# A change to a kernel

A Trainium2 kernel in raw Bass. Each change is traced through the code before it is run; then its result is given, and at the end why.

## The inputs

From the reference program:

~~~python
D_MODEL = 1024
BATCH = 1
SEQ = 256
DEPTH = 1
DEC_BATCH = 8
DEC_SEQ = 4
PAST_LEN = 1024
PAGE_SIZE = 128
NSA_HEADS = 8
NSA_KV_HEADS = 2
NSA_GROUP = NSA_HEADS // NSA_KV_HEADS
NSA_DH = 64
CMP_BLOCK = 32
CMP_STRIDE = 16
CMP_HIDDEN = 128
SLC_BLOCK = 64
SLC_TOPK = 16
WINDOW = 512
Q_BLOCK = 128
HG_HEADS = 4
HG_DK = 128
HG_DV = 128
HG_CHUNK = 64
N_EXPERTS = 32
TOP_K = 4
D_EXPERT = D_MODEL
SWIGLU_LIMIT = 7.0
SWIGLU_ALPHA = 1.702
EPS = 1e-6
NEG_INF = -1e30
FORCE_SCORE = 1e4
Q_W = NSA_HEADS * NSA_DH
KV_W = NSA_KV_HEADS * NSA_DH
NSA_GATE_W = 3 * NSA_HEADS
HG_QK_W = HG_HEADS * HG_DK
HG_V_W = HG_HEADS * HG_DV
SPLIT_SIZES = (Q_W, KV_W, KV_W, KV_W, KV_W, KV_W, KV_W, NSA_GATE_W, HG_QK_W, HG_QK_W, HG_V_W, HG_V_W, D_MODEL, D_MODEL)
IN_W = sum(SPLIT_SIZES)
kernel_name = 'nsa_hgrn2_gated_moe_decode_step'
~~~

The reference program's inputs, by name, type and shape:

~~~text
x_prompt: float32 [1, 256, 1024]
x_sample: float32 [8, 4, 1024]
c_prompt: float32 [1, 1024]
c_sample: float32 [8, 1024]
cache_cmp: float32 [1, 80, 128, 2, 2, 64]
cache_sel: float32 [1, 80, 128, 2, 2, 64]
state_win: float32 [1, 8, 512, 2, 2, 64]
state_hgrn: float32 [1, 8, 4, 128, 128]
page_table: int32 [8, 8]
w_ada: float32 [1, 1024, 6144]
b_ada: float32 [1, 6144]
norm_mix_pre: float32 [1, 1024]
norm_mix_post: float32 [1, 1024]
norm_ffn_pre: float32 [1, 1024]
norm_ffn_post: float32 [1, 1024]
w_in: float32 [1, 1024, 5400]
cmp_pe: float32 [1, 2, 32, 64]
cmp_w1: float32 [1, 2, 2048, 128]
cmp_w2: float32 [1, 2, 128, 64]
hg_lb_logits: float32 [2, 512]
hg_norm: float32 [1, 128]
w_branch_a: float32 [1, 512, 1024]
w_branch_b: float32 [1, 512, 1024]
w_out: float32 [1, 1024, 1024]
w_router: float32 [1, 1024, 32]
b_router: float32 [1, 32]
w_up: float32 [1, 32, 1024, 2048]
b_up: float32 [1, 32, 2048]
w_down: float32 [1, 32, 1024, 1024]
b_down: float32 [1, 32, 1024]
~~~

## The kernel

This version passes the check below. Parts that the changes do not touch are left out, as marked.

~~~python
from contextlib import ExitStack
import numpy as np
import concourse.bass as bass
from concourse import mybir
F32 = mybir.dt.float32
I32 = mybir.dt.int32
U32 = mybir.dt.uint32
ALU = mybir.AluOpType
ACT = mybir.ActivationFunctionType
AX = mybir.AxisListType.X
P = 128
D = 1024
KD = D // P
TP, NB, TS = 256, 8, 4
NS = NB * TS
PAST, PAGE = 1024, 128
NPG = PAST // PAGE
G, R, DH, H = 2, 4, 64, 8
WIN = 512
NCMP = PAST // 16 - 1
NCMP_P = TP // 16 - 1
# ... lines 22 to 26 left out
for _n, _w in (("q", 512), ("kc", 128), ("vc", 128), ("ks", 128), ("vs", 128), ("kw", 128), ("vw", 128), ("gn", 24),
               ("hq", 512), ("hf", 512), ("hi", 512), ("hg", 512), ("ga", 1024), ("gb", 1024)):
    OFF[_n] = IN_W
    IN_W += _w
ZW = OFF["ga"]
NZ = -(-ZW // 512)
# ... lines 33 to 38 left out
SEL_W = PAST + NS
# ... lines 40 to 45 left out
def _put(name, a):
    t = np.zeros((P, a.shape[1]), np.float32)
    t[:a.shape[0]] = a
    CONSTS[name] = (sum(x.shape[1] for x in _cat), a.shape[1])
    _cat.append(t)
def const_table():
    _cat.clear()
    p = np.arange(P)
    _put("ident", np.eye(P))
    _put("pages", (p[:, None] == (p // 16)[None, :]) * 1.0)
    _put("p16", (p % 16)[:, None])
    _put("tri", (p[:, None] <= p[None, :]) * 1.0)
    _put("stri", (p[:, None] < p[None, :]) * 1.0)
    dist = P + p[:, None] - np.arange(2 * P)[None, :]
    _put("nd", np.where(dist >= 0, -dist, FAR))
    for i in range(2):
        dist = i * P + p[:, None] - (16 * np.arange(16)[None, :] + 31)
        _put(f"ndc{i}", np.where(dist >= 0, -dist, FAR))
    _put("rowv", np.stack([(p >= 31) * 1.0, np.ones(P)], 1))
# ... lines 65 to 70 stand in the diff
    _put("slot1", np.broadcast_to(np.arange(1, SLOT + 1), (P, SLOT)))
    _put("chunk0", np.broadcast_to(SLOT * np.arange(NCHUNK) - 1, (P, NCHUNK)))
    rb, rr, rt = p // 16, (p // 4) % 4, p % 4
    _put("rdiag", (rr[:, None] == np.arange(4)[None, :]) * 1.0)
    _put("expand", (np.arange(NS)[:, None] == (rb * TS + rt)[None, :]) * 1.0)
    _put("gsum", ((rb[:, None] == rb[None, :]) & (rt[:, None] == rt[None, :])) * 1.0)
    _put("slope", np.stack([2.0 ** -(g * R + rr + 1.0) for g in range(G)], 1))
    qpos = PAST + rt
    nb, nt = np.arange(NS) // TS, np.arange(NS) % TS
    new = np.where((nb[None, :] == rb[:, None]) & (nt[None, :] <= rt[:, None]),
                   -(rt[:, None] - nt[None, :]).astype(np.float64), FAR)
    at = np.arange(PAST)
    _put("ndsel", np.concatenate([-(qpos[:, None] - (8 * (at % P) + at // P)[None, :]), new], 1))
    at = np.arange(WIN)
    d = qpos[:, None] - (PAST - WIN + 4 * (at % P) + at // P)[None, :]
    _put("ndwin", np.concatenate([np.where(d < WIN, -d, FAR), new], 1))
    _put("ndcs", -(qpos[:, None] - (16 * np.arange(64)[None, :] + 31)))
    return np.concatenate(_cat, 1).astype(np.float32)
# ... lines 89 to 102 stand in the diff
RING_AT = {s: n for n, s in enumerate(RING)}
def slab_at(i):
    return i % 3
# ... lines 106 to 108 left out
UNITS = [(i, branch, g) for i in range(2) for branch in range(3) for g in range(G)]
# ... lines 110 to 114 left out
        before = [s for s in after_ if s in todo]
# ... lines 116 to 157 left out
        for half in range(2):
# ... lines 159 to 166 left out
        for n, (s, (engine, us, before)) in enumerate(todo.items()):
# ... lines 168 to 173 left out
        engine, us, _ = todo.pop(s)
# ... lines 175 to 180 left out
def build(nc, A, O):
    with ExitStack() as ctx:
        arena_w = 53200
        arena = ctx.enter_context(nc.sbuf_tensor("arena", [P, arena_w], F32))
        banks = [ctx.enter_context(nc.psum_tensor(f"bank{i}", [P, 512], F32)) for i in range(8)]
        sems = {}
        def S(name):
            name = STEP_OF[name][0] if name in STEP_OF else name
            if name not in sems:
                sems[name] = ctx.enter_context(nc.semaphore(name))
            return sems[name]
        def after(eng, name):
            eng.wait_ge(S(name), STEP_OF[name][1])
        place = {"at": 0}
        def take(n, *shape):
            a = place["at"]
            place["at"] = a + n
            assert place["at"] <= arena_w, place["at"]
            return view(a, n, *shape)
        def view(a, n, *shape):
            v = arena[:, a:a + n]
            if len(shape) == 2:
                v = v.rearrange("p (a b) -> p a b", b=shape[1])
            elif len(shape) == 3:
                v = v.rearrange("p (a b c) -> p a b c", b=shape[1], c=shape[2])
            elif len(shape) == 4:
                v = v.rearrange("p (a b c d) -> p a b c d", b=shape[1], c=shape[2], d=shape[3])
            return v
        ctab = take(CONST.shape[1])
        def C(name, rows=P, r0=0):
            o, w = CONSTS[name]
            return ctab[r0:r0 + rows, o:o + w]
        ident = C("ident")
        x_at = place["at"]
        x = take(3 * D, 3, D)
        mod = take(8 * P, 8, P)
        mod0 = take(4 * P, 4, P)
        gate_rows = take(2 * D, 2, D)
        mod_rows_at = place["at"]
        mod_rows = take(4 * D, 2, 2, D)
        ones = take(P)
        wr = take(KD * E, KD, E)
        br = take(E)
# ... lines 224 to 230 stand in the diff
        sm = {"at": 0}
        def tiny(n):
            a = sm["at"]
# ... lines 234 to 241 left out
        sg_gate = tiny(3 * 24).rearrange("p (a b) -> p a b", b=24)
# ... lines 243 to 248 left out
        pconst = tiny(2)
# ... lines 250 to 260 left out
        z = take(3 * ZW, 3, ZW)
        gates = take(2 * KD * (TP + NS), NGATE, TP + NS)
# ... lines 263 to 271 left out
        bada = view(misc, 8 * P, 8, P)
# ... lines 273 to 276 left out
        peT = view(misc + 10 * P + KD * 32 + 4 * P, 32)
        prow = view(misc + 10 * P + KD * 32 + 4 * P + 64, 2 * P, 2, P)
        raw_at = arena_w - 4096
# ... lines 280 to 286 stand in the diff
        sel_raw = [view(slab0 + 4096 * ((b // 2 + 1) % 3) + 2048 * (b % 2) if b < 6 else gates_at + 2048 * (b - 6), 2048, 8, 256)
                   for b in range(NB)]
        sSs_at = kept + 2048
        sSs = view(sSs_at, 2 * SEL_W, 2, SEL_W)
        pTs_at = sSs_at + 2 * SEL_W
# ... lines 292 to 297 stand in the diff
        h_rows = mod.rearrange("p a b -> p (a b)")
        dram = {}
        def internal(name, shape):
# ... lines 301 to 318 left out
        NC_ALL = NB * NCMP + NCMP_P
        gate_at = x_at + 3 * D + 12 * P
        kcT = view(gate_at, 520)
        vcb = view(gate_at + 520, 9 * P, 9, P)
        w2 = view(gate_at + 520 + 9 * P, 2 * DH, 2, DH)
        w1 = view(mod_rows_at, 4 * D, 32, P)
# ... lines 325 to 342 left out
        gl = ftake(3 * 512, 3, 512)
        lb = mod0.rearrange("p a b -> p (a b)")
# ... lines 345 to 393 left out
        bias = view(mod_rows_at, 2 * D)
# ... lines 395 to 410 left out
        def _(sp):
            sp.dma_start(ctab[:, 0:FIRST], A["const"][:, 0:FIRST]).then_inc(S("ld_const0"), 16)
            sp.dma_start(pt8[0:NPG], A["page_table"].rearrange("b n -> n b"), allow_slow_non_contiguous=True).then_inc(S("ld_pt8"), 16)
# ... lines 414 to 421 left out
            for v in range(2):
                sp.dma_start(w1[DH * v:DH * v + DH], A["cmp_w1"][0, v].rearrange("(s d) h -> d s h", d=DH)).then_inc(S("ld_w1"), 16)
# ... lines 424 to 438 left out
            for j in range(4):
                src = A["b_ada"][0].rearrange("(n j c) -> j n c", j=4, c=P)[j, 4:12]
                sp.dma_start(bada[32 * j:32 * j + 32], src.unsqueeze(0).broadcast_to([32, 8, P])).then_inc(S("ld_bada"), 16)
# ... lines 442 to 454 left out
            sp.wait_ge(S("mod_v"), 12)
            sp.dma_start(arena[:, kept:kept + 2 * 1024].rearrange("p (b c) -> p b c", b=2),
                         A["state_win"][0, 6:8].rearrange("b (p s) k g d -> p b (s k g d)", s=4)).then_inc(S("ld_win2"), 16)
            sp.wait_ge(S("zin_a"), NZ)
            sp.wait_ge(S("zin_v"), NZ)
# ... lines 460 to 472 left out
            sp.dma_start(lb, A["hg_lb_logits"][0:1].broadcast_to([P, 512])).then_inc(S("ld_hg"), 16)
# ... lines 474 to 565 left out
        def _(pe):
# ... lines 567 to 569 left out
            mm(banks[6][:, 0:NB], C("pages", NPG), pt_f[0:NPG], start=True, stop=True).then_inc(S("idx_ps"), 1)
# ... lines 571 to 573 left out
            last.then_inc(S("sct_ps"), 1)
            pe.wait_ge(S("ld_pe"), 48)
            nc.tensor.transpose(banks[4][:, 0:32], pe_rows[0:32], ident[0:32, 0:32])
            nc.tensor.transpose(banks[4][:, 64:88], brow[0:24], ident[0:24, 0:24]).then_inc(S("peT_ps"), 1)
# ... lines 578 to 599 left out
            def position_terms():
                after(pe, "peT")
                pe.wait_ge(S("hT"), 3)
                for s in range(32):
                    for v in range(2):
                        half = slice(DH * v, DH * v + DH)
                        last = mm(banks[6 + v][0:1, 0:P], peT[half, s:s + 1], w1[half, s], start=s == 0, stop=s == 31)
                last.then_inc(S("prow_ps"), 1)
# ... lines 608 to 610 left out
                last.then_inc(S("pconst_ps"), 1)
            def convolve(g):
                for s in range(32):
                    for v in range(2):
                        half = slice(DH * v, DH * v + DH)
                        src = kvT[half, g, s % 16].rearrange("p (b c) -> p b c", c=64)[:, :, s // 16:s // 16 + NCMP]
                        last = mm(banks[2 * g + v][:, 0:NB * NCMP], w1[half, s], src, start=s == 0, stop=s == 31)
# ... lines 618 to 624 stand in the diff
                for k in range(KD):
                    for j in range(4):
                        last = mm(bank[32 * j:32 * j + 32, 0:P], scT[:, k], slabs[slab_at(i)][:, k, P * j:P * j + P],
                                  start=k == 0, stop=k == KD - 1)
                last.then_inc(S("slab_used"), 1)
            for q in range(4):
                pe.wait_ge(S(f"pair_out{q}"), NB)
            pe.wait_ge(S("ld_w1"), 48)
            convolve(0)
            after(pe, "peT")
# ... lines 635 to 647 stand in the diff
                for g in range(2):
                    last = mm(banks[4 + b // 4][0:NCMP, P * (b % 4) + DH * g:P * (b % 4) + DH * g + DH],
                              geT[:, 1, g, NCMP * b:NCMP * b + NCMP], w2[:, 1], start=True, stop=True)
            last.then_inc(S("comp_ps"), 1)
            def sample_inputs():
                pe.wait_ge(S("zin_a"), 3)
                pe.wait_ge(S("zin_v"), 3)
                pe.wait_ge(S("mod_v"), 11)
# ... lines 656 to 659 left out
                last.then_inc(S("sq_ps"), 1)
                pe.wait_ge(S("mod_v"), 12)
# ... lines 662 to 664 left out
                last.then_inc(S("own_ps"), 1)
            def compressed_scores():
                after(pe, "sq")
                after(pe, "own_T")
                for g in range(G):
                    for b in range(NB):
                        mm(banks[7 * g][32 * (b // 2):32 * (b // 2) + 32, 0:NCMP], qb(g, b),
                           kcT[DH * g:DH * g + DH, NCMP * b:NCMP * b + NCMP], start=b % 2 == 0, stop=b % 2 == 1)
                for g in range(G):
                    last = mm(banks[7 * g][:, 320:320 + 2 * NS], qf[DH * g:DH * g + DH].rearrange("p b r t -> p (b r t)"),
                              knT[DH * g:DH * g + DH].rearrange("p n t -> p (n t)"), start=True, stop=True)
                after(pe, "sg_gate")
                mm(banks[0][:, 400:424], C("expand", NS), sg_gate[0:NS, 2], start=True, stop=True).then_inc(S("score_ps"), 1)
                pe.wait_ge(S("zin_a"), NZ - 1)
# ... lines 679 to 686 stand in the diff
                for g in range(2):
                    mm(banks[4][DH * g:DH * g + DH, 160:160 + NCMP_P], w2[:, 0], geTo[:, 0, g, 0:NCMP_P], start=True, stop=True)
                for g in range(2):
                    last = mm(banks[5][0:NCMP_P, 160 + DH * g:160 + DH * g + DH], geTo[:, 1, g, 0:NCMP_P], w2[:, 1],
                              start=True, stop=True)
                last.then_inc(S("own_comp"), 1)
            def importance():
                after(pe, "imp")
                pe.wait_ge(S("zin_a"), NZ)
                pe.wait_ge(S("zin_v"), NZ)
                mm(banks[2][:, 0:32], C("gsum"), imp, start=True, stop=True).then_inc(S("imp_ps"), 1)
            qb = lambda g, b: qz[DH * g:DH * g + DH, 32 * b:32 * b + 32]
            four = lambda b: slice(32 * (b // 2), 32 * (b // 2) + 32)
            def to_ring(what, n):
# ... lines 701 to 705 left out
                else:
                    pe.wait_ge(S("zin_v"), NZ - 1)
                    pe.wait_ge(S("zin_a"), NZ - 1)
                return banks[6 + at % 2]
            def window_keys(b):
                pe.wait_ge(S("ld_win" if b < 6 else "ld_win2"), 16)
                bank = to_ring("win", b)
                for s in range(4):
                    last = nc.tensor.transpose(bank[:, P * s:P * s + P], win_raw[b][:, s, 0:P], ident)
                last.then_inc(S("tr_ps"), 1)
            def window_scores(b):
                pe.wait_ge(S("tr"), RING_AT["win", b] + 1)
                if b == 0:
                    pe.wait_ge(S("zin_a"), NZ)
                    pe.wait_ge(S("zin_v"), NZ)
                for g in range(G):
                    last = mm(banks[1 + 2 * g][four(b), :], qb(g, b), kTb[b % 2][DH * g:DH * g + DH, 0:512],
                              start=b % 2 == 0, stop=b % 2 == 1)
                last.then_inc(S("score_b"), 1)
            def selected_keys(b):
                pe.wait_ge(S(f"ld_raw{b}" if b < 4 else f"ld_sel{b}"), 48 if b < 4 else 16)
                for half in range(2):
                    bank = to_ring("sel", 2 * b + half)
# ... lines 729 to 731 left out
            def selected_scores(b):
                pe.wait_ge(S("tr"), RING_AT["sel", 2 * b + 1] + 1)
                if b == 0:
                    pe.wait_ge(S("scores_in"), 1)
                    after(pe, "own_a")
                for c in range(2):
                    for g in range(G):
                        last = mm(banks[2 - g + 2 * c][four(b), :], qb(g, b), kTb[b % 2][DH * g:DH * g + DH, 512 * c:512 * c + 512],
                                  start=b % 2 == 0, stop=b % 2 == 1)
                last.then_inc(S("score_b"), 1)
            def probs_T(what, n, done):
                pe.wait_ge(S("probs"), done)
                bank = to_ring(what, n)
                src, w, tiles = {"cmp": (sSc, NCMP, 1), "win_p": (sSw, WIN_W, 5), "sel_p": (sSs, SEL_W, 9)}[what]
                for t in range(2 * n, min(2 * n + 2, tiles)):
                    c = min(P, w - P * t)
                    for g in range(G):
                        last = nc.tensor.transpose(bank[0:c, 256 * (t % 2) + P * g:256 * (t % 2) + P * g + P],
# ... lines 750 to 752 left out
            def compressed_values():
                pe.wait_ge(S("tr"), RING_AT["cmp", 0] + 1)
                after(pe, "own_v")
                for b in range(NB):
                    last = mm(out_of(b), pTs[0:NCMP, 0, b], vcb[0:NCMP, b], start=True, stop=False)
# ... lines 758 to 766 left out
                            last = mm(out_of(b), pTs[0:NS, t, b], zc(2, new, P), start=False, stop=what == "sel_p")
                if 2 * n + 1 >= tiles:
                    last.then_inc(S("pv_ps"), 1)
# ... lines 770 to 776 stand in the diff
                    if n == 11:
                        sample_inputs()
                    continue
# ... lines 780 to 786 left out
                def columns(k, c, w):
                    if n == 0:
                        return slab[:, k].rearrange("p (g r d) -> p r g d", g=G, r=R)[:, c // P:(c + w) // P]
# ... lines 790 to 797 left out
                        wj = min(P, w - P * j)
                        last = mm(b2[32 * j:32 * j + 32, 0:wj], hT[:, k, 2 * P:2 * P + NS], columns(k, P * j, wj),
                                  start=first, stop=final)
# ... lines 801 to 810 stand in the diff
            window_scores(1)
            window_keys(3)
            compressed_values()
# ... lines 814 to 831 left out
            pe.wait_ge(S("zin_a"), NZ)
            pe.wait_ge(S("zin_v"), NZ)
            for i in range(2):
                bank = to_ring("pq", 2 * i)
                for r in range(R):
                    last = nc.tensor.transpose(bank[:, P * r:P * r + P], z[:, i, P * r:P * r + P], ident)
                last.then_inc(S("tr_ps"), 1)
                bank = to_ring("pq", 2 * i + 1)
                for n, name in enumerate(("ks", "kw")):
                    last = nc.tensor.transpose(bank[:, P * n:P * n + P], zc(i, name, P), ident)
# ... lines 842 to 989 left out
            for n in range(8):
                h, half = n // 2, n % 2
# ... lines 992 to 1038 left out
            last.then_inc(S("lg_ps"), 1)
# ... lines 1040 to 1049 left out
            last.then_inc(S("cnt_ps"), 1)
            after(pe, "nch")
            mm(banks[4][:, 0:E], nchT[0:E], C("stri", E)[:, 0:E], start=True, stop=True)
            mm(banks[4][:, E:2 * E], nchT[0:E], C("tri", E)[:, 0:E], start=True, stop=True).then_inc(S("base_ps"), 1)
# ... lines 1054 to 1110 left out
        def _(act):
            fn = nc.scalar.activation
            act.wait_ge(S("ld_c"), 32)
            after(act, "zeroed")
            fn(sc32[0:1 + NB], c9[0:1 + NB], ACT.Silu).then_inc(S("silu_c"), 1)
            def root_mean_square(i, seq):
                r = ROWS[i]
                act.wait_ge(S("ss"), seq + 1)
                fn(rt_[0:r, i:i + 1], ss[0:r, i:i + 1], ACT.Sqrt, bias=eps_t[0:r], scale=1.0 / D).then_inc(S("rms"), 1)
# ... lines 1120 to 1126 left out
            for b in range(NB):
                for q in (0, 2):
                    act.wait_ge(S("pair_ps"), 4 * b + q + 1)
                    nc.scalar.copy(tokens_of(b, q, 0), groups_of(banks[q], 0))
                    nc.scalar.copy(tokens_of(b, q, 1), groups_of(banks[q], 1)).then_inc(S(f"pair_out{q}"), 1)
# ... lines 1132 to 1135 left out
            after(act, "pconst")
            for g in range(G):
                act.wait_ge(S("pre_ps"), g + 1)
                for v in range(2):
                    fn(geT[:, v, g, 0:NB * NCMP], banks[2 * g + v][:, 0:NB * NCMP], ACT.Gelu_apprx_tanh, bias=pconst[:, v:v + 1]
                       ).then_inc(S("gelu"), 1)
            after(act, "comp_ps")
            nc.scalar.copy(kcT[:, 0:NB * NCMP], banks[7][:, 0:NB * NCMP]).then_inc(S("comp_a"), 1)
            def exps(src, width, groups, seq):
                act.wait_ge(S("s_max"), seq)
                for g in groups:
                    last = fn(src[:, g, 0:width], src[:, g, 0:width], ACT.Exp, bias=sa_max[:, g:g + 1], accum_out=sa_sum[:, g:g + 1])
                last.then_inc(S("s_exp"), 1)
            def in_place(name, w, func, done):
                act.wait_ge(S("zin_v"), done)
                act.wait_ge(S("zin_a"), done)
                o = OFF[name]
                fn(z[:, 0:2, o:o + w], z[:, 0:2, o:o + w], func)
                return fn(z[0:NS, 2, o:o + w], z[0:NS, 2, o:o + w], func)
            for n in range(NZ):
                w = min(512, ZW - 512 * n)
                b0, b1, b2 = (banks[1 + 3 * (n % 2) + v] for v in range(3))
                act.wait_ge(S("slab_used"), SLABS.index(("w", n)) + 1)
                last = nc.scalar.copy(z[:, 0, 512 * n:512 * n + w], b0[:, 0:w])
                for j in range(0, -(-w // P), 2):
                    wj = min(P, w - P * j)
                    last = nc.scalar.copy(z[0:32, 2, 512 * n + P * j:512 * n + P * j + wj], b2[32 * j:32 * j + 32, 0:wj])
                last.then_inc(S("zin_a"), 1)
                if n == 3:
                    act.wait_ge(S("zin_v"), 3)
                    act.wait_ge(S("zin_a"), 3)
                    fn(sg_gate[:, 0:2], z[:, 0:2, OFF["gn"]:OFF["gn"] + 24], ACT.Sigmoid)
                    fn(sg_gate[0:NS, 2], zc(2, "gn", 24), ACT.Sigmoid).then_inc(S("sg_gate"), 1)
                if n == 5:
# ... lines 1170 to 1182 stand in the diff
                return banks[6 + at % 2]
            def keys_out(what, b, half):
                bank = from_ring(what, b if what == "win" else 2 * b + half)
# ... lines 1186 to 1188 left out
                nc.scalar.copy(kTb[b % 2][:, 512 * half:512 * half + 512], bank[:]).then_inc(S("tr"), 1)
            def probs_out(what, n, used):
                bank = from_ring(what, n)
                if used:
                    act.wait_ge(S("pv_ps"), used)
                rows, last_rows, tiles = {"cmp": (P, NCMP, 1), "win_p": (P, NS, 5), "sel_p": (P, NS, 9)}[what]
                for t in range(2 * n, min(2 * n + 2, tiles)):
                    c = last_rows if t == tiles - 1 else rows
                    last = nc.scalar.copy(pTs[0:c, t].rearrange("p b (g c) -> p g b c", g=G),
                                          bank[0:c, 256 * (t % 2):256 * (t % 2) + 256].rearrange("p (g b c) -> p g b c", g=G, b=NB))
# ... lines 1199 to 1204 stand in the diff
            for b in range(2):
                keys_out("sel", b, 0)
                keys_out("sel", b, 1)
# ... lines 1208 to 1214 left out
            fn(lb, lb, ACT.Sigmoid).then_inc(S("lb"), 1)
# ... lines 1216 to 1218 left out
            for i in range(2):
                bank = from_ring("pq", 2 * i)
                fn(qT[:, :, P * i:P * i + P], bank[:].rearrange("p (r t) -> p r t", r=R), ACT.Copy, scale=0.125).then_inc(S("tr"), 1)
                bank = from_ring("pq", 2 * i + 1)
                nc.scalar.copy(kT[:, :, P * i:P * i + P], bank[:, 0:256].rearrange("p (n t) -> p n t", n=2)).then_inc(S("tr"), 1)
# ... lines 1224 to 1228 left out
            nc.scalar.copy(o_ev[:, 0], banks[0][:, 0:P]).then_inc(S("oS"), 1)
            for n in range(2):
                bank = from_ring("out", n)
                for g in range(G):
                    last = nc.scalar.copy(onT[DH * g:DH * g + DH, :, 256 + 16 * n:272 + 16 * n].rearrange("p r (b t) -> p r b t", t=TS),
                                          bank[DH * g:DH * g + DH, 0:P].rearrange("p (b g r t) -> p g r b t", b=4, g=G, r=R)[:, g])
                last.then_inc(S("tr"), 1)
            def exps_of(u):
                i, branch, g = UNITS[u]
                width = P * (i + 1) if branch else NCMP_P
                act.wait_ge(S("p_max"), u + 1)
                for r in range(R):
                    at = R * (u % 2) + r
                    last = fn(sP[u % 2][:, r, 0:width], sP[u % 2][:, r, 0:width], ACT.Exp, bias=pr_max[:, at:at + 1],
                              accum_out=pr_sum[:, at:at + 1])
                last.then_inc(S("p_exp"), 1)
            def probs_T_out(u, t):
# ... lines 1246 to 1249 left out
                nc.scalar.copy(pTp[u % 2][0:n, t], banks[2][0:n, :].rearrange("p (r t) -> p r t", r=R)).then_inc(S("ppT"), 1)
# ... lines 1251 to 1257 left out
            fn(gl[0:NS, 2], zc(2, "hf", 512), ACT.Ln).then_inc(S("gl"), 1)
# ... lines 1259 to 1268 left out
            def hgrn_inputs_out(i):
# ... lines 1270 to 1276 left out
                nc.scalar.copy(hkT, banks[6][:].rearrange("p (h t) -> p h t", h=HH)).then_inc(S("hg_cp"), 1)
                act.wait_ge(S("hg_cp"), i + 1)
                fn(ebT, bT, ACT.Exp).then_inc(S("ebT"), 1)
            def hgrn_decays(i, h):
                act.wait_ge(S("hd"), HH * i + h + 1)
                fn(dks[h % 2], dks[h % 2], ACT.Exp)
                fn(dqs[h % 2], dqs[h % 2], ACT.Exp).then_inc(S("he"), 1)
            def hgrn_end_decays(i):
                act.wait_ge(S("kd_d"), i + 1)
                fn(dks[0][:, 0:4], dks[0][:, 0:4], ACT.Exp).then_inc(S("kd_e"), 1)
            def hgrn_keys_out(i):
                act.wait_ge(S("kh_ps"), i + 1)
                nc.scalar.copy(kh, banks[6][:]).then_inc(S("kh"), 1)
            def hgrn_result_out(i):
# ... lines 1291 to 1293 left out
                nc.scalar.copy(oh, banks[5][:].rearrange("p (h v) -> p h v", h=HH)).then_inc(S("oh_cp"), 1)
            def gates_out(j):
                act.wait_ge(S("gate_ps"), j + 1)
                nc.scalar.copy(gates[:, j], banks[7][:, 0:TP + NS]).then_inc(S("gate_out"), 1)
# ... lines 1298 to 1311 left out
            fn(sb_[:, 5], sb_[:, 0], ACT.Exp, scale=-1.0).then_inc(S("ebT"), 1)
            act.wait_ge(S("kd_d"), 3)
            fn(sb_[:, 6], sb_[:, 6], ACT.Exp).then_inc(S("kd_e"), 1)
            act.wait_ge(S("kh_ps"), 3)
            nc.scalar.copy(kh_s[0:NS], banks[6][0:NS, :]).then_inc(S("kh"), 1)
            act.wait_ge(S("gate_out"), NGATE)
            fn(gates, gates, ACT.Sigmoid).then_inc(S("gate_sig"), 1)
            act.wait_ge(S("o_ps"), 2 * HH + 1)
            nc.scalar.copy(oh_s[0:NS], banks[5][0:NS, :].rearrange("p (h v) -> p h v", h=HH)).then_inc(S("oh_cp"), 1)
# ... lines 1321 to 1342 left out
            for i in range(3):
                r = ROWS[i]
                act.wait_ge(S("top"), i + 1)
                fn(wts[0:r, i], top8[0:r, 0:4], ACT.Exp, bias=negtop[0:r], accum_out=wsum[0:r]).then_inc(S("wexp"), 1)
# ... lines 1347 to 1351 left out
            nc.scalar.copy(xr, banks[5][:]).then_inc(S("xr"), 1)
            act.wait_ge(S("xcT_ps"), 1)
            nc.scalar.copy(xcT_half, by_half).then_inc(S("xcT"), 1)
            with act.Fori(0, n_chunks) as c:
                act.wait_ge(S("gate"), c + 1)
                fn(sg, gt, ACT.Sigmoid, scale=1.702).then_inc(S("sig"), 1)
                act.wait_ge(S("xr_ps"), c + 2)
                nc.scalar.copy(xr, banks[5][:]).then_inc(S("xr"), 1)
                act.wait_ge(S("xcT_ps"), c + 2)
                nc.scalar.copy(xcT_half, by_half).then_inc(S("xcT"), 1)
                act.wait_ge(S("piece_used"), c * 12 + 12)
                act.wait_ge(S("st_yc"), c * 32)
                nc.scalar.copy(yc, banks[4][:]).then_inc(S("yc"), 1)
            act.wait_ge(S("st_yc"), n_chunks * 32)
            nc.scalar.copy(gathered, eps_t).then_inc(S("all_out"), 1)
# ... lines 1367 to 1369 left out
        def _(dve):
# ... lines 1371 to 1377 left out
            V.tensor_copy(pt_f[0:NPG], pt8[0:NPG]).then_inc(S("pt_f"), 1)
            after(dve, "idx_ps")
            dve.wait_ge(S("ld_const0"), 16)
            link(dve, "dve", V.scalar_tensor_tensor(idx_f, banks[6][:, 0:NB], 16.0, C("p16").broadcast_to([P, NB]), ALU.mult, ALU.add))
            V.tensor_copy(idxu, idx_f).then_inc(S("idx"), 1)
            after(dve, "sct_ps")
            V.tensor_copy(scT, banks[7][:, 0:KD * 32].rearrange("p (k r) -> p k r", r=32)).then_inc(S("sct"), 1)
            after(dve, "peT_ps")
# ... lines 1386 to 1399 left out
            for b in range(NB):
                for q in (1, 3):
                    dve.wait_ge(S("pair_ps"), 4 * b + q + 1)
                    V.tensor_copy(tokens_of(b, q, 0), groups_of(banks[q], 0))
# ... lines 1404 to 1410 stand in the diff
                        last = V.tensor_copy(prow[0:1, v], banks[6 + v][0:1, 0:P])
                    last.then_inc(S("prow"), 1)
# ... lines 1413 to 1419 stand in the diff
            shift, scale = modT[:, 0:8], modT[:, 8:16]
            link(dve, "dve", V.scalar_tensor_tensor(scale, scale, 1.0, biasT[:, 16:24].unsqueeze(2).broadcast_to([P, 8, 32]),
                                                    ALU.add, ALU.mult))
# ... lines 1423 to 1430 left out
            after(dve, "comp_ps")
            V.tensor_copy(vcb[0:NCMP, 0:4], banks[4][0:NCMP, :].rearrange("p (b c) -> p b c", b=4))
            V.tensor_copy(vcb[0:NCMP, 4:8], banks[5][0:NCMP, :].rearrange("p (b c) -> p b c", b=4)).then_inc(S("comp_v"), 1)
            link(dve, "dve", V.tensor_copy(ss[:, 3:4], eps_t))
# ... lines 1435 to 1440 stand in the diff
                                                 banks[0][:, 0:P].rearrange("p (r b t) -> p r b t", r=R, b=NB), 0.125, None, ALU.mult))
                pair = qz.rearrange("p (b c) -> p b c", c=64)
                twos = qf.rearrange("p (b u) r t -> p b u (r t)", u=2)
                V.tensor_copy(pair[:, :, 0:16], twos[:, :, 0])
                V.tensor_copy(pair[:, :, 48:64], twos[:, :, 1])
                V.tensor_copy(knT, banks[0][:, P:P + 2 * NS].rearrange("p (n t) -> p n t", n=2)).then_inc(S("sq"), 1)
# ... lines 1447 to 1453 stand in the diff
                return V.scalar_tensor_tensor(dst, nd, C("slope")[:, g:g + 1], bank, ALU.mult, ALU.add)
            def compressed_softmax():
                after(dve, "score_ps")
                for g in range(G):
                    last = biased(sSc[:, g, 0:NCMP], g, C("ndcs")[:, 0:NCMP], banks[7 * g][:, 0:NCMP])
                link(dve, "dve", last)
                link(dve, "dve", V.tensor_reduce(sa_coef, sSc[:, :, 0:NCMP], AX, ALU.max))
                V.tensor_scalar(sa_max, sa_coef, -1.0, None, ALU.mult).then_inc(S("s_max"), 1)
                for g in range(G):
                    biased(sSs[:, g, PAST:], g, C("ndsel")[:, PAST:], banks[7 * g][:, 320:320 + NS])
                link(dve, "dve", V.tensor_tensor(sa_gate3.rearrange("p (a r) -> p a r", r=R),
                                                 banks[0][:, 400:424].rearrange("p (a r) -> p a r", r=R),
                                                 C("rdiag").unsqueeze(1).broadcast_to([P, 6, R]), ALU.mult))
# ... lines 1467 to 1469 left out
                for g in range(G):
                    last = V.tensor_scalar(sSc[:, g, 0:NCMP], sSc[:, g, 0:NCMP], sa_coef[:, g:g + 1], None, ALU.mult)
                link(dve, "dve", last)
                imp3 = imp.rearrange("p (g j) -> p g j", g=G)
                for g in range(G):
# ... lines 1475 to 1489 stand in the diff
                    V.tensor_tensor(mod[:, n - 4], banks[7 * (n % 2)][:, 0:P], bada[:, n - 4], ALU.add).then_inc(S("mod_v"), 1)
                    if n == 11:
# ... lines 1492 to 1500 left out
                if n == NZ - 2:
                    compressed_softmax()
            after(dve, "own_comp")
            V.tensor_copy(vcb[0:NCMP_P, 8], banks[5][0:NCMP_P, 160:160 + P]).then_inc(S("own_v"), 1)
            dve.wait_ge(S("ld_wn"), 16 * 12)
            dve.wait_ge(S("mod_v"), 12)
            V.tensor_tensor(mod[:, 0:2], mod[:, 0:2], wn[:, 0:2], ALU.mult)
            V.scalar_tensor_tensor(mod[:, 4:6], mod[:, 4:6], 1.0, wn[:, 2:4], ALU.add, ALU.mult)
            V.tensor_tensor(mod[:, 6:8], mod[:, 6:8], wn[:, 4:6], ALU.mult).then_inc(S("mod_w"), 1)
            for g in range(G):
                last = V.tensor_scalar(sSw[:, g, 0:WIN], C("ndwin")[:, 0:WIN], C("slope")[:, g:g + 1], None, ALU.mult)
            link(dve, "dve", last)
            link(dve, "dve", V.tensor_reduce(sa_new, sSw[:, :, WIN:], AX, ALU.max))
            after(dve, "imp_ps")
            impg3 = impg.rearrange("p (g j) -> p g j", g=G)
            cand3 = cand.rearrange("p (g j) -> p g j", g=G)
            link(dve, "dve", V.tensor_copy(impg, banks[2][:, 0:32]))
            link(dve, "dve", V.tensor_reduce(lowest, impg3[:, :, 0:14], AX, ALU.min))
            for g in range(G):
                last = V.scalar_tensor_tensor(cand3[:, g, 0:14], impg3[:, g, 0:14], lowest[:, g:g + 1], C("jp1")[:, 1:15],
# ... lines 1521 to 1523 left out
            for g in range(G):
                last = V.tensor_scalar(dmask[:, 16 * g:16 * g + 16], C("jp1"), dropj[:, g:g + 1], -1e30, ALU.is_equal, ALU.mult)
# ... lines 1526 to 1554 left out
            V.tensor_tensor(lb, lb, oml, ALU.subtract).then_inc(S("lb_d"), 1)
# ... lines 1556 to 1562 left out
            V.tensor_tensor(hf2, hf2, lb[0:NS], ALU.add).then_inc(S("f"), 1)
# ... lines 1564 to 1626 left out
                V.tensor_tensor(src[0:r], src[0:r], zc(i, "hg", 512).rearrange("p (h v) -> p h v", h=HH), ALU.mult
                                ).then_inc(S("oh"), 1)
# ... lines 1629 to 1651 left out
            def hgrn_masked(i, h):
# ... lines 1653 to 1655 left out
                V.tensor_tensor(att, banks[4][:, 0:P], C("tri"), ALU.mult).then_inc(S("att"), 1)
# ... lines 1657 to 1683 left out
            V.tensor_tensor(vm[0:NS], zc(2, "hi", 512).unsqueeze(1).broadcast_to([NS, NB, 512]),
                            C("bmask", NS).unsqueeze(2).broadcast_to([NS, NB, 512]), ALU.mult).then_inc(S("vm"), 1)
# ... lines 1686 to 1697 left out
            V.tensor_tensor(att_s[0:NS], banks[4][0:NS, 0:P].rearrange("p (h t) -> p h t", h=HH),
                            C("bt32", NS).unsqueeze(1).broadcast_to([NS, HH, NS]), ALU.mult).then_inc(S("att"), 1)
# ... lines 1700 to 1705 left out
            for n in range(8):
                h, half = n // 2, n % 2
# ... lines 1708 to 1818 left out
        def _(pool):
# ... lines 1820 to 1831 left out
            for b in range(6):
                if b % 2 == 0:
                    pool.wait_ge(S("slab_used"), len(SLABS) - 2 + b // 2)
                gather_selected(b)
            after(pool, "mod_w")
            for j in range(4):
                at = modd.rearrange("r (n j c) -> j r n c", j=4, c=P)[j]
                pool.dma_start(at[0:1], mod[32 * j:32 * j + 1]).then_inc(S("st_mod"), 16)
# ... lines 1840 to 1847 left out
            half = rows.shape[1] // 2
# ... lines 1849 to 1891 left out
~~~

## The check

Each version is built for the chip and then run in the instruction-level simulator with its race detector on. The run must end, and the outputs must be finite and agree with the reference within bounds. A version can fail by a data race, a semaphore race, a deadlock, NaN or inf, wrong values, a read of memory that it has not written, or a refusal by the build. The simulator fills memory that was never written with NaN and refuses most reads of bytes that still belong to an earlier tile.

## Change 1, to the kernel above

~~~diff
--- before.py
+++ after.py
@@ -65,6 +65,7 @@
     b32 = np.arange(NS) // TS
     same = b32[:, None] == b32[None, :]
     _put("bt32", (same & (np.arange(NS)[:, None] <= np.arange(NS)[None, :])) * 1.0)
+    _put("stack32", (p[:, None] % NS == np.arange(NS)[None, :]) * 1.0)
     _put("bmask", (b32[:, None] == np.arange(NB)[None, :]) * 1.0)
     _put("jp1", np.broadcast_to(np.arange(1, 17), (P, 16)))
     _put("iota", np.broadcast_to(np.arange(E), (P, E)))
@@ -89,14 +90,15 @@
 CONST = const_table()
 FIRST = 2 * P + 1
 STEPS = {
-    "pe_step": ('idx_ps', 'sct_ps', 'peT_ps', 'prow_ps', 'pconst_ps', 'modT_ps', 'comp_ps', 'sq_ps', 'own_ps', 'score_ps', 'own_pre', 'own_comp', 'imp_ps', 'lg_ps', 'cnt_ps', 'base_ps'),
-    "act_step": ('silu_c', 'comp_a', 'sg_gate', 'hf_sig', 'own_a', 'lb', 'gl', 'gate_sig', 'all_out'),
+    "pe_step": ('idx_ps', 'sct_ps', 'peT_ps', 'prow_ps', 'pconst_ps', 'modT_ps', 'comp_ps', 'sq_ps', 'own_ps', 'score_ps', 'own_part', 'own_pre', 'imp_ps', 'own_comp', 'lg_ps', 'cnt_ps', 'base_ps'),
+    "act_step": ('silu_c', 'comp_a', 'sg_gate', 'hf_sig', 'own_parts', 'own_a', 'lb', 'gl', 'gate_sig', 'all_out'),
     "dve_step": ('zeroed', 'zero_t', 'pt_f', 'idx', 'sct', 'peT', 'prow', 'pconst', 'comp_v', 'affine', 'sq', 'own_T', 'imp', 'own_v', 'mod_w', 'lb_d', 'f', 'hk', 'vm', 's_free', 's_kq', 'onS', 'nch', 'tab'),
 }
-SLABS = [("a", n) for n in range(4)] + [("w", 0), ("a", 4), ("a", 5), ("w", 1)]
-for _n in range(6, 9):
-    SLABS += [("a", _n), ("w", _n - 4)]
-SLABS += [("a", 9), ("a", 10), ("a", 11), ("w", NZ - 2), ("w", NZ - 1)]
+SLABS = [("a", n) for n in range(6)] + [("w", 0)]
+for _n in range(6, 10):
+    SLABS += [("a", _n), ("w", _n - 5)]
+SLABS += [("a", 10), ("a", 11), ("w", NZ - 2), ("w", NZ - 1)]
+FRONT = 6
 RING = ([("win", 0), ("win", 1), ("cmp", 0)] + [("win", b) for b in range(2, NB)] + [("sel", n) for n in range(6)]
         + [("win_p", t) for t in range(3)] + [("sel", n) for n in range(6, 2 * NB)] + [("pq", n) for n in range(4)]
         + [("sel_p", t) for t in range(5)] + [("out", n) for n in range(2)])
@@ -224,7 +226,7 @@
         tab = take(3 * E).bitcast(I32)
         rowu = take(12).bitcast(U32)
         zero_t = take(P)
-        take(NB * NPG)
+        take(NB * NPG - NS)
         pt8 = take(NB).bitcast(I32)
         idxu = take(NB).bitcast(U32)
         small = take(768)
@@ -280,7 +282,7 @@
         assert misc + 10 * P + KD * 32 + 4 * P + 64 + 2 * P <= raw_at
         raw = [view(raw_at + 2048 * i if i < 2 else slab0 + 2 * 4096 + 2048 * (i - 2), 2048, 8, 256) for i in range(4)]
         geT = view(raw_at, 4 * 520, 2, 2, 520)
-        kvTo = view(raw_at + 4 * 520, 2 * 16 * 16, 2, 16, 16)
+        kvTo = view(raw_at + 4 * 520 - 8, 2 * 16 * 16 + 8)
         gates_at = n_t + 3 * ZW
         kept = misc + 448
         win_raw = [view(gates_at + 1024 * b if b < 6 else kept + 1024 * (b - 6), 1024, 4, 256) for b in range(NB)]
@@ -292,6 +294,7 @@
         pTs = view(pTs_at, 9 * 256, 9, NB, 32)
         oml = view(pTs_at + 6 * 256, 512)
         geTo = view(pTs_at + 8 * 256, 64, 2, 2, 16)
+        parts = view(pTs_at + 7 * 256, 2 * P, 2, P)
         sSc = view(pTs_at + 9 * 256, 128, 2, 64)
         assert pTs_at + 9 * 256 + 128 <= arena_w
         wn = view(raw_at + 4 * 520 + 512, 6 * P, 6, P)
@@ -618,7 +621,7 @@
                 last.then_inc(S("pre_ps"), 1)
             def modulation(i):
                 n = SLABS[i][1]
-                bank = banks[4 + n % 2] if n < 4 else banks[7 * (n % 2)]
+                bank = banks[4 + n % 2] if n < FRONT else banks[7 * (n % 2)]
                 pe.wait_ge(S(f"ld_slab{slab_at(i)}"), 16 * slab_use(i))
                 if n >= 2:
                     pe.wait_ge(S("mod_v"), n - 1)
@@ -635,13 +638,15 @@
             for n in range(3):
                 modulation(n)
             position_terms()
-            modulation(3)
+            for n in range(3, FRONT):
+                modulation(n)
             for n in range(4):
                 pe.wait_ge(S("mod_v"), n + 1)
                 last = nc.tensor.transpose(banks[6][:, P * n:P * n + P], mod0[:, n], ident)
             last.then_inc(S("modT_ps"), 1)
             convolve(1)
             pe.wait_ge(S("gelu"), 4)
+            pe.wait_ge(S("mod_v"), FRONT)
             for g in range(2):
                 mm(banks[7][DH * g:DH * g + DH, 0:NB * NCMP], w2[:, 0], geT[:, 0, g, 0:NB * NCMP], start=True, stop=True)
             for b in range(NB):
@@ -679,8 +684,14 @@
                 pe.wait_ge(S("zin_v"), NZ - 1)
                 for s in range(32):
                     for v in range(2):
-                        last = mm(banks[4 + v][:, P:P + 2 * NCMP_P], w1[DH * v:DH * v + DH, s],
-                                  kvTo[DH * v:DH * v + DH, :, s % 16, s // 16:s // 16 + NCMP_P], start=s == 0, stop=s == 31)
+                        half = slice(DH * v, DH * v + DH)
+                        last = mm(banks[4 + v][32 * (s % 4):32 * (s % 4) + 32, 0:P], kvTo[half, 32 * (s % 16) + s // 16:32 * (s % 16) + s // 16 + 32],
+                                  w1[half, s], start=s < 4, stop=s >= 28)
+                last.then_inc(S("own_part"), 1)
+            def own_sums():
+                after(pe, "own_parts")
+                for v in range(2):
+                    last = mm(banks[4 + v][:, 256:256 + NS], parts[:, v], C("stack32"), start=True, stop=True)
                 last.then_inc(S("own_pre"), 1)
             def own_values():
                 pe.wait_ge(S("gelu"), 6)
@@ -770,7 +781,7 @@
             after(pe, "affine")
             after(pe, "comp_a")
             after(pe, "comp_v")
-            for i in range(4, len(SLABS)):
+            for i in range(FRONT, len(SLABS)):
                 what, n = SLABS[i]
                 if what == "a":
                     modulation(i)
@@ -801,10 +812,11 @@
                 last.then_inc(S("slab_used"), 1)
                 if n == NZ - 2:
                     compressed_scores()
-            own_values()
+            own_sums()
             for b in range(2):
                 window_keys(b)
             importance()
+            own_values()
             probs_T("cmp", 0, 1)
             window_scores(0)
             window_keys(2)
@@ -1170,13 +1182,14 @@
                     in_place("hq", 512, ACT.Silu, 4)
                     in_place("hf", 512, ACT.Sigmoid, 5).then_inc(S("hf_sig"), 1)
                     exps(sSc, NCMP, (0, 1), 1)
-                    after(act, "own_pre")
+                    after(act, "own_part")
                     for v in range(2):
-                        fn(geTo[:, v, :, 0:NCMP_P], banks[4 + v][:, P:P + 2 * NCMP_P].rearrange("p (g c) -> p g c", g=G),
-                           ACT.Gelu_apprx_tanh, bias=pconst[:, v:v + 1]).then_inc(S("gelu"), 1)
-            after(act, "own_comp")
-            nc.scalar.copy(kcT[:, NB * NCMP:NC_ALL], banks[4][:, 160:160 + NCMP_P]).then_inc(S("own_a"), 1)
-            in_place("hg", 512, ACT.Silu, NZ)
+                        last = nc.scalar.copy(parts[:, v], banks[4 + v][:, 0:P])
+                    last.then_inc(S("own_parts"), 1)
+            after(act, "own_pre")
+            for v in range(2):
+                fn(geTo[:, v], banks[4 + v][:, 256:256 + NS].rearrange("p (g c) -> p g c", g=G),
+                   ACT.Gelu_apprx_tanh, bias=pconst[:, v:v + 1]).then_inc(S("gelu"), 1)
             def from_ring(what, n):
                 at = RING_AT[what, n]
                 act.wait_ge(S("tr_ps"), at + 1)
@@ -1199,6 +1212,9 @@
                 last.then_inc(S("tr"), 1)
             for b in range(2):
                 keys_out("win", b, 0)
+            after(act, "own_comp")
+            nc.scalar.copy(kcT[:, NB * NCMP:NC_ALL], banks[4][:, 160:160 + NCMP_P]).then_inc(S("own_a"), 1)
+            in_place("hg", 512, ACT.Silu, NZ)
             probs_out("cmp", 0, 0)
             for b in range(2, NB):
                 keys_out("win", b, 0)
@@ -1404,7 +1420,7 @@
                     V.tensor_copy(tokens_of(b, q, 1), groups_of(banks[q], 1)).then_inc(S(f"pair_out{q}"), 1)
                 if 1 <= b <= 2:
                     normed_rows(b)
-            for n in range(4):
+            for n in range(FRONT):
                 if n == 3:
                     after(dve, "prow_ps")
                     for v in range(2):
@@ -1413,7 +1429,11 @@
                     after(dve, "pconst_ps")
                     V.tensor_copy(pconst, banks[7][:, 256:258]).then_inc(S("pconst"), 1)
                 dve.wait_ge(S("slab_used"), n + 1)
-                V.tensor_copy(mod0[:, n], banks[4 + n % 2][:, 0:P]).then_inc(S("mod_v"), 1)
+                if n < 4:
+                    V.tensor_copy(mod0[:, n], banks[4 + n % 2][:, 0:P]).then_inc(S("mod_v"), 1)
+                else:
+                    dve.wait_ge(S("ld_bada"), 64)
+                    V.tensor_tensor(mod[:, n - 4], banks[4 + n % 2][:, 0:P], bada[:, n - 4], ALU.add).then_inc(S("mod_v"), 1)
             after(dve, "modT_ps")
             fresh = banks[6][:].rearrange("p (n r) -> p n r", r=32)
             link(dve, "dve", V.tensor_tensor(modT, fresh, biasT[:, 0:16].unsqueeze(2).broadcast_to([P, 16, 32]), ALU.add))
@@ -1435,6 +1455,7 @@
             V.tensor_copy(ss[:, 3:4], eps_t).then_inc(S("affine"), 1)
             def sample_inputs():
                 V.memset(imp, 0.0)
+                V.memset(kvTo[:, 512:], 0.0)
                 link(dve, "dve", V.memset(qz, 0.0))
                 after(dve, "sq_ps")
                 link(dve, "dve", V.tensor_scalar(qf.rearrange("p b r t -> p r b t"),
@@ -1447,7 +1468,7 @@
                 after(dve, "own_ps")
                 for v in range(2):
                     for g in range(G):
-                        last = V.tensor_copy(kvTo[DH * v:DH * v + DH, g],
+                        last = V.tensor_copy(kvTo[DH * v:DH * v + DH, 0:512].rearrange("p (s g c) -> p g s c", g=G, c=16)[:, g],
                                              banks[7][DH * g:DH * g + DH, 256 * v:256 * v + 256].rearrange("p (c s) -> p s c", s=16))
                 last.then_inc(S("own_T"), 1)
             def biased(dst, g, nd, bank):
@@ -1475,15 +1496,14 @@
                     last = V.tensor_reduce(imp3[:, g, 0:14], sSc[:, g, 4:60].rearrange("p (j s) -> p j s", s=4), AX, ALU.add)
                 link(dve, "dve", last)
                 V.tensor_tensor(imp3[:, :, 0:14], imp3[:, :, 0:14], sSc[:, :, 3:56:4], ALU.add).then_inc(S("imp"), 1)
-                after(dve, "own_pre")
+                after(dve, "own_part")
                 for g in range(G):
                     biased(sSw[:, g, WIN:], g, C("ndwin")[:, WIN:], banks[7 * g][:, 320 + NS:320 + 2 * NS])
                 after(dve, "imp")
                 for g in range(G):
                     last = V.tensor_scalar(sSc[:, g, 0:NCMP], sSc[:, g, 0:NCMP], sa_gate[:, g:g + 1], None, ALU.mult)
                 last.then_inc(S("probs"), 1)
-            dve.wait_ge(S("ld_bada"), 64)
-            for i in range(4, len(SLABS)):
+            for i in range(FRONT, len(SLABS)):
                 what, n = SLABS[i]
                 dve.wait_ge(S("slab_used"), i + 1)
                 if what == "a":
~~~

### Trace

1. The diff in order.
 - `_put("stack32", ...)` adds 32 columns to the constant table.
 - `STEPS` gains `own_part` and `own_parts`, and `own_comp` moves behind `imp_ps`.
 - `SLABS` is reordered and `FRONT = 6` is added.
 - `take(NB * NPG)` becomes `take(NB * NPG - NS)`.
 - `kvTo` becomes flat, 520 wide, and starts 8 words earlier.
 - `parts` is placed at `pTs_at + 7 * 256`.
 - PE: modulations 4 and 5 move to the front in banks 4/5, with a wait `mod_v` 6 before `comp_ps`.
 - PE: the own-block convolution becomes four column tiles, `own_sums` is added, and `own_values` moves behind `importance`.
 - ACT: it copies `parts`, Gelu follows the loop, and `own_a` and `hg` follow two window copies.
 - DVE: front loop of six, memset of the `kvTo` tail, new `kvTo` writes, `own_pre` becomes `own_part`, and the `ld_bada` wait moves.

2. Slab order. ZW = 512 + 6·128 + 24 + 4·512 = 3352, so NZ = 7. New indices: a0–a5 at 0–5, w0 at 6, a6 7, w1 8, a7 9, w2 10, a8 11, w3 12, a9 13, w4 14, a10 15, a11 16, w5 17, w6 18. That is 19 entries, each once, as before. `range(FRONT, len(SLABS))` on PE and DVE starts at index 6, and ACT uses `SLABS.index(("w", n)) + 1`. Trips agree.

3. Front banks. Trip n=3 waits `mod_v` 2, n=4 waits 3, n=5 waits 4; each bank 4/5 value has been copied before reuse. `comp_ps` writes banks 4/5 only after `pe.wait_ge(S("mod_v"), FRONT)`. Then a6 takes bank 0 and a7 bank 7. Bank 0 held a convolution read under `gelu` 4; bank 7 is released by `after(pe, "comp_a")`. Closed.

4. Can the earlier `dve.wait_ge(S("ld_bada"), 64)` deadlock? It stands at n=4. PE reaches `slab_used` 6 with only `mod_v` 4, so SP waits up to that value do not depend on bada. Whether SP issues bada behind a larger wait is in left-out lines; the printed lines show no cycle. `mod` occupies its own 8·P, not overlaid by `w1` (at `mod_rows_at`) or `kcT` (at `gate_at`). A possible early `h_rows` use would precede `hT` 3, which PE awaits before `prow_ps`, and DVE awaits that before n=4.

5. `kvTo` bytes: raw_at+2072 to raw_at+2592. `geT` ends at raw_at+2080, but its last row uses only 0:504 of 520, so the eight shared words are idle columns 512–519. `wn` begins at raw_at+2592. No overlap of live data. The earlier `raw` contents were read before `convolve(0)`, which waits `pair_out`.

6. Does the sliding window read unwritten words? Layout is 32·s + 16·g + c. For s=0 the slice is 0:32. For s=16 it is 1:33. For s=31 it is 481:513, and word 512 is zeroed by `V.memset(kvTo[:, 512:], 0.0)`. For s//16=1 the column c=15 takes a neighbour, which `NCMP_P` = 15 leaves out later. The memset precedes `link(dve, "dve", V.memset(qz, 0.0))` and the `own_T` increment; PE waits `own_T`. Finite everywhere.

7. Accumulation. Output rows 32·(s%4), N=128, K=64. s=0..3 start one group in each quadrant; s=28..31 stop them. The Trainium skill's PSUM page states that the clear covers a bank on the quadrants written, so the four groups in one bank are independent. The two row halves write different banks, 4 and 5. The result rows p hold (g,c) = p%32, and `stack32` sums the four: lhsT `parts[:, v]` [128,128], rhs [128,32], output 256:288. Values match the old sum.

8. Banks 4/5 at that time. w5 used banks 4,5,6; PE waits `zin_a` and `zin_v` 6. w6 uses 1,2,3. ACT copies after `own_part`; `own_sums` waits `own_parts`; Gelu waits `own_pre`; `own_values` waits `gelu` 6, so columns 160:288 of bank 5 are free. ACT then reads bank 4 and DVE bank 5. No conflict.

9. Step order. PE increments score_ps, own_part, own_pre, imp_ps, own_comp, the new tuple order. ACT increments hf_sig, own_parts, own_a. DVE increments imp before own_v, unchanged.

10. Deadlock? ACT leaves its loop after w6, then waits `own_pre`; PE issues w6, then `own_sums`, needing only `own_parts` from trip n=5. PE then does window keys 0/1, `importance` (needs DVE `imp` and zin 7), `own_values`. ACT copies windows 0/1 without `own_comp`, then waits for it. `probs_T("cmp")` follows on PE. DVE waits `own_comp` after its loop. No cycle.

11. DVE's `own_pre` to `own_part`: the bank 0/7 reads were already covered by `score_ps`; the convolution that read `kvTo` and `w1` ends at `own_part`, so anything overlaid there is still protected. PE's ring write of bank 7 for window 1 is guarded by lines partly left out; the former `own_values` before it awaited ACT's Gelu, and `own_sums` now awaits ACT's `own_parts`, which follows the same `exps`, so the move takes away no DVE ordering.

12. `parts` covers slot 7 of `pTs`, and `oml` covers slots 6 and 7. Is `oml` filled while PE still reads `parts`? The read `V.tensor_tensor(lb, lb, oml, ALU.subtract)` suggests a load near the printed `lb` DMA, which follows SP waits for zin 7; those do not order it behind `own_sums`. Further waits there are left out.

13. Layout bears on this. With X = raw_at − misc, kept = misc+448 gives pTs_at = misc+4608, `oml` misc+6144:6656, `parts` misc+6400:6656, `geTo` misc+6656. The assert gives X ≥ 2944. `wn` spans X+2592:X+3360, and is live until `mod_w`, after `geTo` is read. With X from 2944 to 3296, `oml` overlaps `wn`, so the version before needed any `oml` load after `mod_w`; `mod_w` follows `own_comp`, hence `own_sums`. Then `parts` is safe from `oml`. For X above 3040 `parts` would meet `wn` itself; X cannot be formed from printed lines. Slots 7 are otherwise written only by `sel_p`, much later.

14. Space: constants +32, hole −32. `hg` moved later on ACT still precedes `lb` and `gl`. `stack32` lies beyond `FIRST`, with the other late constants that PE already reads.

15. No certain fault is found. The riskiest access is PE's read of `parts` in memory shared with `oml`; the `mod_w` chain closes it for the likely layout. The forecast is a pass, with a data race in that region as the remaining chance.

Verdict before the run: it passes the check (chance of passing: 69 in 100).

### Result

The version passed the check. It also gave the right result on a Trainium2 chip.

## Why change 1 passed

A near version failed with a data race:

~~~text
PsumBankConflict: PSUM bank conflict (core 0): DVE READ(bank5) and the earlier Activation READ(bank5) both use PSUM bank 5, partitions 0-31, and nothing orders them: the earlier instruction is Activation instruction #80 and engine DVE is only synchronized with Activation instructions through #78.
Prior Instruction I-4373 : ACT Activation out=[dt.float32@arena_set+52847:[[53200, 128], [1, 32]]] in=[dt.float32@bank5_set+256:[[512, 128], [1, 32]], dt.float32@arena_set+14699:[[53200, 128], [1, 1]], 1, 0] func=ActivationFunctionType.Gelu_apprx_tanh  update:S[gelu]++1
[cut]
~~~

From that version to this one:

~~~diff
--- before.py
+++ after.py
@@ -91,5 +91,5 @@
 FIRST = 2 * P + 1
 STEPS = {
-    "pe_step": ('idx_ps', 'sct_ps', 'peT_ps', 'prow_ps', 'pconst_ps', 'modT_ps', 'comp_ps', 'sq_ps', 'own_ps', 'score_ps', 'own_part', 'own_pre', 'own_comp', 'imp_ps', 'lg_ps', 'cnt_ps', 'base_ps'),
+    "pe_step": ('idx_ps', 'sct_ps', 'peT_ps', 'prow_ps', 'pconst_ps', 'modT_ps', 'comp_ps', 'sq_ps', 'own_ps', 'score_ps', 'own_part', 'own_pre', 'imp_ps', 'own_comp', 'lg_ps', 'cnt_ps', 'base_ps'),
     "act_step": ('silu_c', 'comp_a', 'sg_gate', 'hf_sig', 'own_parts', 'own_a', 'lb', 'gl', 'gate_sig', 'all_out'),
     "dve_step": ('zeroed', 'zero_t', 'pt_f', 'idx', 'sct', 'peT', 'prow', 'pconst', 'comp_v', 'affine', 'sq', 'own_T', 'imp', 'own_v', 'mod_w', 'lb_d', 'f', 'hk', 'vm', 's_free', 's_kq', 'onS', 'nch', 'tab'),
~~~

The place where this could most easily break is the shared PE counter. `after()` waits for a step's position in its `STEPS` tuple, so the tuple must match the order in which PE increments. The change moves `own_values()` behind `importance()`, so PE increments `own_pre` (12), `imp_ps` (13), `own_comp` (14). The passing tuple has that order.

The near version listed `own_comp` 13th and `imp_ps` 14th. There `after(dve, "own_comp")` is met by the increment that `importance()` makes. That function waits for `imp` and for `zin_a` and `zin_v` at `NZ`, not for the Gelu. DVE could therefore read bank 5 while ACT's `Gelu_apprx_tanh` still reads it at column 256, which is the message's pair. The DVE side is likely the copy `V.tensor_copy(vcb[0:NCMP_P, 8], banks[5]...)`.

With the right order, count 14 comes from the last matmul of `own_values()`, which follows `pe.wait_ge(S("gelu"), 6)`. Both Gelu reads are then ordered before the DVE read, and the matmul results that DVE copies exist. The counting rule comes from the code. The Trainium skill's PSUM page says that two engines reading one bank and quadrant at once do collide.

The trace in hindsight. Steps 8 and 9 decided it: `own_values` waits for `gelu` 6, and the tuple order equals PE's increment order. Step 9 gave that in one line, while step 15 ranked the `parts`/`oml` sharing as riskier.

Steps 4, 11, 12 and 13 rested partly on left-out lines. The near version's message, with the same layout, now fixes step 13's X. The second Gelu writes at 52847, so `geTo` is 52815, `pTs_at` 50767, misc 46159 and `raw_at` 49104: X is 2945. That is below 3040, so `parts` (misc+6400) lies clear of `wn`, which ends at misc+6305. The simulator found no race between `parts` and `oml`, and no deadlock from the earlier `ld_bada` wait.

To carry over. When a change moves a step whose waits are counted by its position in a shared tuple, list the engine's increments in issue order and compare them with the tuple entry by entry, since a swap lets a wait pass on the wrong step.
